# Layer step with feed-forwards, RWKV recurrence, memory attention and pooling

A Trainium2 kernel in Tile, and a series of changes to it. Each change is traced through the code, then its result is given.

The kernel carries 256 prompt tokens and 8 sample tokens as NT = 264 columns through a first FFN, a mixing stage and a second FFN. Weights stream through `nxt`, which splits each raw block into a float32r high part on ACT and a remainder on DVE; `mm3` then accumulates three products in PSUM. Side work such as `attn_prompt`, `attn_sample`, `tri_gen`, `chain_gen` and `sample_gen` is written as generators, and `run_due` places a slice of each one that is due into the code at every tick. SBUF tiles share slots by tag, for example ten `c4k` slots and three `kc` slots. A tile's slot is passed on when all accesses to it are done, and data dependencies between engines are ordered by generated semaphores.

## The inputs

The reference program's inputs, by name, type and shape:

~~~text
x_prompt: float32 [1, 256, 2048]
x_sample: float32 [8, 1, 2048]
mem_prompt: float32 [1, 256, 2048]
cache_mem_k: float32 [1, 8, 256, 4, 128]
cache_mem_v: float32 [1, 8, 256, 4, 128]
state_wkv: float32 [1, 8, 16, 64, 64]
state_shift: float32 [1, 8, 1, 3360]
state_pool: float32 [1, 8, 15, 512]
ffn1_norm_g: float32 [1, 2048]
ffn1_w_gate: float32 [1, 2048, 5504]
ffn1_w_up: float32 [1, 2048, 5504]
ffn1_w_down: float32 [1, 5504, 2048]
mix_norm_g: float32 [1, 2048]
w_in: float32 [1, 2048, 10528]
pool_group_w: float32 [1, 4, 128, 128]
pool_scale: float32 [1, 512]
pool_out: float32 [1, 512, 2048]
rwkv_mu: float32 [1, 3360]
rwkv_w0: float32 [1, 1024]
rwkv_w_up: float32 [1, 64, 1024]
rwkv_a0: float32 [1, 1024]
rwkv_a_up: float32 [1, 64, 1024]
rwkv_g_up: float32 [1, 160, 1024]
rwkv_k_k: float32 [1, 1024]
rwkv_k_a: float32 [1, 1024]
rwkv_r_k: float32 [1, 16, 64]
rwkv_ln_g: float32 [1, 1024]
rwkv_ln_b: float32 [1, 1024]
rwkv_out: float32 [1, 1024, 2048]
mem_norm_g: float32 [1, 2048]
w_mem_k: float32 [1, 2048, 512]
w_mem_v: float32 [1, 2048, 512]
xattn_out: float32 [1, 512, 2048]
w_o: float32 [1, 2048, 2048]
ffn2_norm_g: float32 [1, 2048]
ffn2_w_gate: float32 [1, 2048, 5504]
ffn2_w_up: float32 [1, 2048, 5504]
ffn2_w_down: float32 [1, 5504, 2048]
final_norm_g: float32 [2048]
~~~

## The kernel

This version passes the check below. Parts that the changes do not touch are left out, as marked.

~~~python
import math
from contextlib import ExitStack
import concourse.bass as bass
import concourse.tile as tile
from concourse import mybir
from concourse.masks import make_identity
from concourse._compat import with_exitstack
F32 = mybir.dt.float32
F32R = mybir.dt.float32r
AF = mybir.ActivationFunctionType
ALU = mybir.AluOpType
AX = mybir.AxisListType
P = 128
D = 2048
SEQ = 256
NB = 8
NT = SEQ + NB
FF = 5504
NF = FF // P
KD = D // P
PW = 512
RW = 1024
HEADS = 16
NFT = RW // P
RPW = 3360
XW = 512
NM = 256
ZP, ZR, ZQ, ZG = 0, 512, 3872, 4384
CH = 64
NCH = SEQ // CH
RMS_EPS = 1e-6
GN_EPS = 64e-5
DECAY = math.exp(-0.5)
ATT_SCALE = 128 ** -0.5
WIN = (2, 4, 8, 16)
HK = 1024
GATE_AHEAD = 3
LOOK = 3
FIRST = tuple((k, k + 2) for k in range(0, 16, 2))
NF1 = 2
MEM_AT = 7
MEM_END = 9
PAIR = 2 * NT + 48
@with_exitstack
def step_kernel(ctx: ExitStack, tc: tile.TileContext, I, O):
    nc = tc.nc
    PE, ACT, DVE, POOL, SP = nc.tensor, nc.scalar, nc.vector, nc.gpsimd, nc.sync
    PSUM = bass.MemoryType.PSUM
    DRAM = bass.MemoryType.DRAM
    cst = ctx.enter_context(tc.tile_pool(name="cst", bufs=1))
    wp = ctx.enter_context(tc.tile_pool(name="wp", bufs=LOOK + 1))
    xp = ctx.enter_context(tc.tile_pool(name="xp", bufs=1))
    pacc = ctx.enter_context(tc.tile_pool(name="pacc", bufs=4, space=PSUM))
    pms = ctx.enter_context(tc.tile_pool(name="pms", bufs=4, space=PSUM))
    dr = ctx.enter_context(tc.tile_pool(name="dr", bufs=1, space=DRAM))
    uid = [0]
    def nm(s):
        uid[0] += 1
        return f"{s}_{uid[0]}"
    def sb(pool, shape, tag, dt=F32, bufs=None):
        kw = {} if bufs is None else {"bufs": bufs}
        return pool.tile(shape, dt, tag=tag, name=nm(tag), **kw)
    def ps(shape=(P, 512)):
        return pms.tile(list(shape), F32, tag="ps", name=nm("ps"))
    def acc_tile():
        return pacc.tile([P, 512], F32, tag="acc", name=nm("acc"))
    def pool_ctx(name, side=None):
        kw = {} if side is None else {"side": side}
        cm = tc.tile_pool(name=name, bufs=1, reuse_waits="tile", **kw)
        return cm
    ident = sb(cst, [P, P], "ident")
    ones = sb(cst, [P, P], "ones")
    DVE.memset(ones, 1.0)
    make_identity(nc, ident)
    warm = ps()
    def wake(n):
        for _ in range(n):
            PE.matmul(warm[:, 0:P], lhsT=ones, rhs=ones, start=True, stop=True)
    wake(6)
    blk = sb(cst, [P, P], "blk")
    POOL.memset(blk, 0.0)
    POOL.memset(blk[0:64, 0:64], 1.0)
    POOL.memset(blk[64:128, 64:128], 1.0)
    mask = sb(cst, [P, P], "mask")
    mtmp = sb(wp, [P, HK], "whi", F32)[:, 0:P]
    for dst, base in ((mask, 0), (mtmp, 64)):
        for c0, cmp in ((0, ALU.is_gt), (64, ALU.is_ge)):
            POOL.affine_select(out=dst[:, c0:c0 + 64], in_=ones[:, 0:64], compare_op=cmp,
                               fill=0.0, base=base, pattern=[[1, 64]], channel_multiplier=-1)
    POOL.tensor_copy(out=mask[64:128, :], in_=mtmp[64:128, :])
    eps_rms = sb(cst, [P, 1], "eps_rms")
    DVE.memset(eps_rms, RMS_EPS)
    tbl = sb(cst, [P, 1], "tbl")
    ACT.activation(tbl, eps_rms, AF.Sqrt)
    eps_gn = sb(cst, [P, 1], "eps_gn")
    DVE.memset(eps_gn, GN_EPS)
    bdec = sb(cst, [P, 1], "bdec")
# ... lines 98 to 101 left out
    def flat(a):
        return a[0]
    win = flat(I["w_in"])
    specs = []
    def half16(name, w, c0, m):
        for k0 in (0, 8):
            specs.append((name, w, k0, 8, c0, m))
    def mem_specs():
        for nme in ("w_mem_k", "w_mem_v"):
            for k0 in range(0, 16, 2):
                specs.append((nme, flat(I[nme]), k0, 2, 0, 512))
# ... lines 113 to 156 left out
    def emit_load(i):
        name, w, k0, n, c0, m = specs[i]
        raw = wp.tile([P, HK], F32, tag="raw", name=f"raw{i}")
# ... lines 160 to 165 left out
        hi = wp.tile([P, HK], F32R, tag="whi", name=f"whi{i}")
        ACT.activation(hi[:, :n * m], raw[:, :n * m], AF.Copy)
        lo = wp.tile([P, HK], F32R, tag="wlo", name=f"wlo{i}")
        DVE.tensor_tensor(out=lo[:, :n * m], in0=raw[:, :n * m], in1=hi[:, :n * m].bitcast(F32), op=ALU.subtract)
        loaded[i] = (hi[:, :n * m].rearrange("p (j c) -> p j c", c=m),
                     lo[:, :n * m].rearrange("p (j c) -> p j c", c=m))
    def spawn(gen, wait=0):
        tasks.append([state["t"] + wait + (not state["in"]), gen])
    def later(wait, fn, *args):
        def g():
            fn(*args)
            return
            yield
        spawn(g(), wait)
    def run_due():
        for t in list(tasks):
            if t[0] <= state["t"]:
                state["in"] = True
                try:
                    t[0] = state["t"] + (next(t[1]) or 1)
                except StopIteration:
                    tasks.remove(t)
                state["in"] = False
    def tick():
        state["t"] += 1
        run_due()
    def drain():
        while tasks:
            tick()
    def nxt(name):
        i = state["i"]
        assert specs[i][0] == name, (specs[i][0], name)
        while state["l"] <= min(i + state["look"], len(specs) - 1):
            emit_load(state["l"])
            state["l"] += 1
        state["i"] = i + 1
        loaded.pop(i - LOOK - 1, None)
        tick()
        return loaded[i][0], loaded[i][1], specs[i][3]
    def mm3(out, wh, wl, xh, xl, first, last):
        PE.matmul(out, lhsT=wh, rhs=xh, start=first, stop=False)
        PE.matmul(out, lhsT=wh, rhs=xl, start=False, stop=False)
        PE.matmul(out, lhsT=wl, rhs=xh, start=False, stop=last)
    def proj(name, nk, xs, m=P):
        acc = acc_tile()
        k = 0
        while k < nk:
            wh, wl, n = nxt(name)
            for j in range(n):
                xh, xl = xs[k]
                mm3(acc[:m, :NT], wh[:, j, :], wl[:, j, :], xh, xl, k == 0, k == nk - 1)
                k += 1
        return acc
    nstate = {}
    def norm_begin():
        nstate["xs"] = []
        nstate["sq"] = sb(xp, [P, NT], "sqs")
    def xtile(d):
        t = sb(xp, [P, PAIR if d < KD - 1 else 2 * NT], f"x{d}", F32R)
        return t[:, 0:NT], t[:, NT:2 * NT]
    def split(dst_pool, src, tag, scale=None, shape=(P, NT)):
        hi = sb(dst_pool, list(shape), tag + "h", F32R)
        lo = sb(dst_pool, list(shape), tag + "l", F32R)
        split_into(hi, lo, src, scale)
        return hi, lo
    def split_into(hi, lo, src, scale=None):
        if scale is None:
            ACT.activation(hi, src, AF.Copy)
            DVE.tensor_tensor(out=lo, in0=src, in1=hi.bitcast(F32), op=ALU.subtract)
        else:
            ACT.activation(hi, src, AF.Identity, scale=scale)
            DVE.scalar_tensor_tensor(out=lo, in0=src, scalar=scale, in1=hi.bitcast(F32),
                                     op0=ALU.mult, op1=ALU.subtract)
    def sq_acc(ht, d):
        sq = nstate["sq"]
        if d == 0:
            ACT.activation(sq, ht, AF.Square)
        else:
            t = sb(xp, [P, NT], "sqt", bufs=2)
            ACT.activation(t, ht, AF.Square)
            POOL.tensor_tensor(out=sq, in0=sq, in1=t, op=ALU.add)
    def norm_tile(ht, d, gcol):
        hi, lo = xtile(d)
        split_into(hi, lo, ht, gcol)
        nstate["xs"].append((hi, lo))
        sq_acc(ht, d)
    def refine(r, x, t):
        DVE.tensor_tensor(out=t, in0=x, in1=r, op=ALU.mult)
        DVE.scalar_tensor_tensor(out=t, in0=t, scalar=-0.5, in1=r, op0=ALU.mult, op1=ALU.mult)
        DVE.scalar_tensor_tensor(out=r, in0=t, scalar=1.5, in1=r, op0=ALU.add, op1=ALU.mult)
    def rsqrt(r, x, t):
        ACT.activation(t, x, AF.Sqrt)
        DVE.reciprocal(r, t)
        refine(r, x, t)
    def norm_end(wait=1):
        rstd = sb(xp, [P, NT], "rstd")
        def fin(sq):
            p = ps()
            PE.matmul(p[:, :NT], lhsT=ones, rhs=sq, start=True, stop=True)
            DVE.tensor_scalar(out=sq, in0=p[:, :NT], scalar1=1.0 / D, scalar2=RMS_EPS, op0=ALU.mult, op1=ALU.add)
            t = sb(xp, [P, NT], "sqt", bufs=2)
            rsqrt(rstd, sq, t)
        later(wait, fin, nstate["sq"])
        return nstate["xs"], rstd
    for tag, n, b in (("sqs", NT, 1), ("rstd", NT, 1), ("sqt", NT, 2), ("fsd", 6, 1), ("frs", 6, 1)):
        sb(xp, [P, n], tag, bufs=b)
    xpair = [xtile(d) for d in range(KD)]
    def dt_(name, shape):
        return dr.tile(list(shape), F32, tag=name, name=name)
    KT_d = dt_("KT_d", [P, 4, NM])
    V_d = dt_("V_d", [NM, XW])
    h_d = dt_("h_d", [KD, P, NT])
    m_d = dt_("m_d", [KD, P, NT])
    bv_d = dt_("bv_d", [NFT, P, NT])
    AR_d = dt_("AR_d", [NCH, P, RW])
    BK_d = dt_("BK_d", [NCH, P, RW])
    VT_d = dt_("VT_d", [NCH, CH, RW])
    U_d = dt_("U_d", [HEADS * NCH, 2, 32, 32])
    W_d = dt_("W_d", [HEADS * NCH, 2, 32, 32])
# ... lines 285 to 295 left out
    def x_load(c):
        csl = slice(FIRST[c][0] * P, FIRST[c][1] * P)
        for i in range(2):
            SP.dma_start(out=xv[i][:, csl], in_=I["x_prompt"][0, i * P:(i + 1) * P, csl])
# ... lines 300 to 342 left out
    def col(name, j=0):
        c = cols[name] + j
        return vec[:, c:c + 1]
    def vectors():
        for i in range(2):
            p = ps()
            n = gsz[i]
            PE.transpose(p[:, :n], vst[i][:n, :], ident[:n, :n])
            DVE.tensor_copy(out=vec[:, gsz[0] * i:gsz[0] * i + n], in_=p[:, :n])
        for dst, src in ((w0h, "rwkv_w0"), (a0h, "rwkv_a0"), (kah, "rwkv_k_a")):
            DVE.tensor_scalar_mul(out=dst, in0=vec[:, cols[src]:cols[src] + 8], scalar1=0.5)
        DVE.tensor_scalar(out=ka1, in0=kah, scalar1=-1.0, scalar2=1.0, op0=ALU.mult, op1=ALU.add)
    h = []
    norm_begin()
    def x_tile(j):
        p = ps()
        for i in range(2):
            PE.transpose(p[:, i * P:(i + 1) * P], xv[i][:, j * P:(j + 1) * P], ident)
        PE.transpose(p[:, SEQ:NT], xsm[:, j * P:(j + 1) * P], ident[:NB, :NB])
        ht = sb(hp, [P, NT], f"h{j}")
        hi, lo = xpair[j]
        split_into(hi, lo, p[:, :NT], g1v[:, j:j + 1])
        (ACT.copy if j % 4 == 3 else DVE.tensor_copy)(out=ht, in_=p[:, :NT])
        nstate["xs"].append((hi, lo))
        h.append(ht)
    NC1 = len(FIRST)
    xsq = sb(st, [P, 2 * NC1 + 1], "xsq")
    xjunk = sb(st, [P, 512], "xjunk", mybir.dt.bfloat16)
    def x_squares(c):
        k0, k1 = FIRST[c]
        for i in range(2):
            ACT.activation(xjunk[:, :(k1 - k0) * P], xv[i][:, k0 * P:k1 * P], AF.Square,
                           accum_out=xsq[:, NC1 * i + c:NC1 * i + c + 1])
    def x_rstd(rstd):
        xs2 = sb(st, [P, P], "xs2")
        SP.dma_start(out=xs2, in_=I["x_sample"].rearrange("b o (s c) -> (b o s) c", c=P))
# ... lines 379 to 397 left out
        DVE.tensor_copy(out=rstd, in_=p[:, :NT])
    def first_tiles(rstd):
        x_tile(0)
        x_tile(1)
# ... lines 402 to 423 left out
    def mem_prep():
# ... lines 425 to 452 left out
        for j in range(14):
            PE.transpose(p[:, j * NB:(j + 1) * NB], ssr[:, j * P:(j + 1) * P], ident[:NB, :NB])
        DVE.tensor_copy(out=sst[:, 0:14, :], in_=p[:, :14 * NB].rearrange("p (j b) -> p j b", b=NB))
        yield 1
        for j in range(KD):
            p = ps()
            for i in range(2):
                PE.transpose(p[:, i * P:(i + 1) * P], mt[i][:, j * P:(j + 1) * P], ident)
            mx.append(split(st, p[:, :NM], f"m{j}", col("mem_norm_g", j), (P, NM)))
            if j == 3:
                ssr = sb(st, [NB, 14 * P], "ssr")
                SP.dma_start(out=ssr[:, 0:RPW - 14 * P], in_=I["state_shift"][0, :, 0, 14 * P:RPW])
            if j % 2:
                yield 1
        p = ps()
        for j in range(14, 27):
            w = 32 if j == 26 else P
            PE.transpose(p[:w, (j - 14) * NB:(j - 13) * NB], ssr[:, (j - 14) * P:(j - 14) * P + w], ident[:NB, :NB])
        DVE.tensor_copy(out=sst[:, 14:26, :], in_=p[:, :12 * NB].rearrange("p (j b) -> p j b", b=NB))
        DVE.tensor_copy(out=sst[0:32, 26, :], in_=p[0:32, 12 * NB:13 * NB])
    def mem_proj():
        for vi, nme in enumerate(("w_mem_k", "w_mem_v")):
            accs = [acc_tile() for _ in range(2)]
            for u in range(8):
                wh, wl, n = nxt(nme)
                for j in range(n):
                    k = 2 * u + j
                    for i in range(2):
                        xh = mx[k][0][:, i * P:(i + 1) * P]
                        xl = mx[k][1][:, i * P:(i + 1) * P]
                        PE.matmul(accs[i], lhsT=xh, rhs=wh[:, j, :], start=k == 0, stop=False)
                        PE.matmul(accs[i], lhsT=xh, rhs=wl[:, j, :], start=False, stop=False)
                        PE.matmul(accs[i], lhsT=xl, rhs=wh[:, j, :], start=False, stop=k == 15)
            kv = [sb(st, [P, XW], f"kv{i}", bufs=2) for i in range(2)]
            for i in range(2):
                (ACT.copy if i else DVE.tensor_copy)(out=kv[i], in_=accs[i])
                SP.dma_start(out=O[2 + vi][0, 0, i * P:(i + 1) * P].rearrange("m h d -> m (h d)"), in_=kv[i])
                if vi == 1:
                    SP.dma_start(out=V_d[i * P:(i + 1) * P, :], in_=kv[i])
            if vi == 0:
                later(1, key_tr, kv)
    def key_tr(kv):
        ktt = sb(st, [P, 4, NM], "ktt")
        for hh in range(0, 4, 2):
            p = ps()
            for q in range(2):
                for i in range(2):
                    PE.transpose(p[:, q * NM + i * P:q * NM + (i + 1) * P],
                                 kv[i][:, (hh + q) * P:(hh + q + 1) * P], ident)
            DVE.tensor_copy(out=ktt[:, hh:hh + 2, :], in_=p.rearrange("p (q m) -> p q m", q=2))
        SP.dma_start(out=KT_d, in_=ktt)
    def ffn(pre, h, xs, rstd, done, pool, tpool, first=None, hook=None):
        gs = [None] * NF
        def glu_a(ag):
            t1 = sb(tpool, [P, NT], "t1", bufs=2)
            DVE.tensor_tensor(out=t1, in0=ag[:, :NT], in1=rstd, op=ALU.mult)
            s1 = sb(tpool, [P, NT], "s1", bufs=2)
            ACT.activation(s1, t1, AF.Sigmoid)
            POOL.tensor_tensor(out=t1, in0=t1, in1=rstd, op=ALU.mult)
            POOL.tensor_tensor(out=s1, in0=s1, in1=t1, op=ALU.mult)
            return s1
        def glu_b(f, s1, au):
            g = sb(tpool, [P, NT], "g", bufs=2)
            DVE.tensor_tensor(out=g, in0=au[:, :NT], in1=s1, op=ALU.mult)
            gs[f] = split(pool(f), g, f"g{f}")
# ... lines 518 to 531 left out
    def hook1(f):
        nonlocal st, stcm
        if f == MEM_AT:
            mem_proj()
        if f == MEM_END:
            drain()
            stcm.__exit__(None, None, None)
            pools["cm"] = pool_ctx("f1b")
            pools["b"] = pools["cm"].__enter__()
# ... lines 541 to 547 left out
    def done1(d):
        if d == 0:
            norm_begin()
        norm_tile(h[d], d, col("mix_norm_g", d))
        SP.dma_start(out=h_d[d], in_=h[d])
# ... lines 553 to 561 left out
    M = sb(Mp, [P, HEADS * NCH, P], "M")
# ... lines 563 to 565 left out
    PC = sb(mp, [P, NFT, NCH], "PC")
# ... lines 567 to 573 left out
    oh = [sb(mp, [P, NT], f"oh{j}", F32R) for j in range(4)]
    ol = [sb(mp, [P, NT], f"ol{j}", F32R) for j in range(4)]
    def softmax(p, n, tag):
        mxv = sb(ew, [P, 1], "smx", bufs=2)
        DVE.tensor_reduce(out=mxv[:n], in_=p, axis=AX.X, op=ALU.max)
        nmx = sb(ew, [P, 1], "snm", bufs=2)
        DVE.tensor_scalar_mul(out=nmx[:n], in0=mxv[:n], scalar1=-ATT_SCALE)
        pr = sb(ew, [P, NM], tag, bufs=2 if tag == "pr" else 1)
        sm = sb(ew, [P, 1], "ssm", bufs=2)
        ACT.activation(pr[:n], p, AF.Exp, bias=nmx[:n], scale=ATT_SCALE, accum_out=sm[:n])
        rv = sb(ew, [P, 1], "srv", bufs=2)
        DVE.reciprocal(rv[:n], sm[:n])
        DVE.tensor_scalar_mul(out=pr[:n], in0=pr[:n], scalar1=rv[:n])
        return pr
    KT = sb(ew, [P, 4, NM], "KT")
    SP.dma_start(out=KT, in_=KT_d)
    V = sb(ew, [P, 2, XW], "V")
    SP.dma_start(out=V, in_=V_d.rearrange("(i p) c -> p i c", p=P))
    def attn_prompt():
        for hh in range(4):
            PT = sb(ew, [P, 2, SEQ], "PT")
            prs = []
            for tt in range(2):
                p = ps()
                PE.matmul(p[:, :NM], lhsT=qT[hh][:, tt * P:(tt + 1) * P], rhs=KT[:, hh, :], start=True, stop=True)
                prs.append(softmax(p[:, :NM], P, "pr"))
                yield 1
            yield 2
            for i in range(2):
                p = ps()
                for tt in range(2):
                    PE.transpose(p[:, tt * P:(tt + 1) * P], prs[tt][:, i * P:(i + 1) * P], ident)
                ACT.activation(PT[:, i, :], p[:, :SEQ], AF.Copy)
            yield 1
            p = ps()
            for i in range(2):
                PE.matmul(p[:, :SEQ], lhsT=V[:, i, hh * P:(hh + 1) * P], rhs=PT[:, i, :], start=i == 0, stop=i == 1)
            split_into(oh[hh][:, :SEQ], ol[hh][:, :SEQ], p[:, :SEQ])
            yield 1
    def attn_sample():
# ... lines 614 to 623 left out
        for b in range(0, NB, 2):
            SP.dma_start(out=qb[:, b:b + 2, :],
                         in_=qs_d[b:b + 2, :].rearrange("b (o x) -> o b x", o=1).broadcast_to([P, 2, XW]))
        def load_k(b):
            kc = sb(ew, [P, 2, XW], "kc", bufs=3)
            SP.dma_start(out=kc, in_=I["cache_mem_k"][0, b].rearrange("(i p) h d -> p i (h d)", p=P))
            kcs.append(kc)
        for b in range(3):
            load_k(b)
        yield 3
        for b in range(NB):
            POOL.tensor_tensor(out=kcs[b], in0=kcs[b], in1=qb[:, b, :].unsqueeze(1).broadcast_to([P, 2, XW]),
                               op=ALU.mult)
            yield 1
            DVE.tensor_reduce(out=sc[:, :, b * 4:(b + 1) * 4],
                              in_=kcs[b].rearrange("p i (h d) -> p i h d", h=4), axis=AX.X, op=ALU.add)
            if b + 3 < NB:
                load_k(b + 3)
            yield 2
        yield 2
        p = ps()
        for i in range(2):
            PE.transpose(p[0:32, i * P:(i + 1) * P], sc[:, i, :], ident)
        pr = softmax(p[0:32, :NM], 32, "prs")
        yield 3
        p = ps()
        for i in range(2):
            PE.transpose(p[:, i * 32:(i + 1) * 32], pr[0:32, i * P:(i + 1) * P], ident[0:32, 0:32])
        prT = sb(ew, [P, 2, NB * 32], "spT")
        POOL.memset(prT, 0.0)
# ... lines 654 to 658 left out
        def load(u):
            i, b = u // 2 % 2, 4 * (u // 4) + 2 * (u % 2)
            vc = sb(ew, [P, 2, XW], "kc", bufs=3)
            SP.dma_start(out=vc, in_=I["cache_mem_v"][0, b:b + 2, i * P:(i + 1) * P].rearrange("b p h d -> p b (h d)"))
            vcs.append(vc)
# ... lines 664 to 694 left out
    def pool_state():
        p = ps()
        for g in range(4):
            PE.transpose(p[:, g * 120:(g + 1) * 120], spr[:, g * P:(g + 1) * P], ident[:120, :120])
        DVE.tensor_copy(out=spT, in_=p[:, :480].rearrange("p (g x) -> p g x", g=4))
# ... lines 700 to 702 left out
    pl = []
    def pool_mix(gw, pooled, g):
        p = ps()
        PE.matmul(p[:, :NT], lhsT=gw, rhs=pooled, start=True, stop=True)
        pl.append(split(mp, p[:, :NT], f"pl{g}", col("pool_scale", g)))
    for g in range(4):
# ... lines 709 to 716 left out
        S = z
        sh = 1
        while sh < w:
# ... lines 720 to 723 left out
            S = S2
            sh *= 2
        ssum = sb(ew, [P, NB], "ssum")
        DVE.tensor_reduce(out=ssum, in_=spT[:, g, :].rearrange("p (b r) -> p b r", r=15)[:, :, 16 - w:15],
                          axis=AX.X, op=ALU.add)
        DVE.tensor_tensor(out=S[:, 15 + SEQ:], in0=ssum, in1=z[:, 15 + SEQ:], op=ALU.add)
        pooled = sb(ew, [P, NT], ("xk", "xr")[g % 2])
        DVE.scalar_tensor_tensor(out=pooled, in0=S[:, 15:], scalar=1.0 / w, in1=z[:, 15:],
                                 op0=ALU.mult, op1=ALU.subtract)
        pf = sb(ew, [P, 16], "pf")
        DVE.tensor_tensor(out=pf[:, :w - 1], in0=S[:, 15:15 + w - 1], in1=rcnt[:, :w - 1], op=ALU.mult)
        DVE.tensor_tensor(out=pooled[:, :w - 1], in0=pf[:, :w - 1], in1=z[:, 15:15 + w - 1], op=ALU.subtract)
        later(7, pool_mix, gw, pooled, g)
    def pool_rows():
        p = ps()
        for g in range(4):
            PE.transpose(p[0:23, g * P:(g + 1) * P], zpl[:, g, :], ident)
        zpo = sb(ew, [23, PW], "BKt")
        ACT.activation(zpo, p[0:23, :], AF.Copy)
        SP.dma_start(out=O[6][0, 0], in_=zpo[0:15, :])
        SP.dma_start(out=O[9][0, :, 14, :], in_=zpo[15:23, :])
    later(4, pool_rows)
    def zmix(acc, m, idx, tag, out=None):
        z = sb(ew, [P, 15 + NT], "zt", bufs=2)
        POOL.memset(z[:m, 0:1], 0.0)
        DVE.tensor_tensor(out=z[:m, 1:1 + NT], in0=acc[:m, :NT], in1=rstd[:m], op=ALU.mult)
        POOL.tensor_copy(out=zlast[:m, idx, :], in_=z[:m, SEQ:SEQ + 9])
        df = sb(ew, [P, 15 + NT], "diff", bufs=2)
        POOL.tensor_tensor(out=df[:m, 0:SEQ], in0=z[:m, 0:SEQ], in1=z[:m, 1:1 + SEQ], op=ALU.subtract)
        POOL.tensor_tensor(out=df[:m, SEQ:NT], in0=sst[:m, idx, :], in1=z[:m, 1 + SEQ:1 + NT], op=ALU.subtract)
        x = sb(ew, [P, NT], tag) if out is None else out
        DVE.scalar_tensor_tensor(out=x[:m], in0=df[:m, 0:NT], scalar=col("rwkv_mu", idx)[:m],
                                 in1=z[:m, 1:1 + NT], op0=ALU.mult, op1=ALU.add)
        return x
# ... lines 758 to 767 left out
    def load_lw(ft):
        fs = slice(ft * P, (ft + 1) * P)
        lw = sb(ew, [P, P], "lw", bufs=2)
        SP.dma_start(out=lw[0:64, :], in_=I["rwkv_w_up"][0, :, fs])
        SP.dma_start(out=lw[64:128, :], in_=I["rwkv_a_up"][0, :, fs])
        lws[ft] = lw
# ... lines 774 to 796 left out
    def key_mix(v, ft, acc):
        xk = v["xk"] = zmix(acc, P, 8 + ft, "xk")
        sq = v["sq"] = sb(ew, [P, NT], "sq")
        ACT.activation(sq, xk, AF.Square, scale=col("rwkv_k_k", ft))
    def key_norm(v, ft):
        p = ps()
        PE.matmul(p[:, :NT], lhsT=blk, rhs=v["sq"], start=True, stop=True)
        sq, xk, km = v["sq"], v["xk"], v["km"]
        DVE.tensor_scalar(out=sq, in0=p[:, :NT], scalar1=1e-24, scalar2=None, op0=ALU.max)
        kk = v["kk"] = sb(ew, [P, NT], "kk")
        t = sb(ew, [P, NT], "rk")
        rsqrt(kk, sq, t)
        DVE.scalar_tensor_tensor(out=kk, in0=xk, scalar=col("rwkv_k_k", ft), in1=kk, op0=ALU.mult, op1=ALU.mult)
        POOL.tensor_tensor(out=km, in0=km, in1=xk, op=ALU.mult)
        POOL.tensor_tensor(out=v["ta"], in0=kk, in1=v["ta"], op=ALU.mult)
    def recv_mix(v, ft, acc):
        fs = slice(ft * P, (ft + 1) * P)
        kk, km, bb, Pt, iP = v["kk"], v["km"], v["ta"], v["Pt"], v["iP"]
        xr = v["xr"] = zmix(acc, P, ft, "xr")
        rk = v["rk"] = sb(ew, [P, NT], "rk")
        DVE.scalar_tensor_tensor(out=rk, in0=xr, scalar=col("rwkv_r_k", ft), in1=km, op0=ALU.mult, op1=ALU.mult)
        AR = v["AR"] = sb(ew, [P, 4, NM], "KT").rearrange("p h m -> p (h m)")[:, 0:NCH * P].rearrange("p (c x) -> p c x", c=NCH)
        DVE.scalar_tensor_tensor(out=AR[:, :, 0:CH], in0=c3(kk), scalar=-1.0, in1=Pt[:, :, 0:CH],
                                 op0=ALU.mult, op1=ALU.mult)
        POOL.tensor_tensor(out=AR[:, :, CH:], in0=c3(xr), in1=Pt[:, :, 1:], op=ALU.mult)
        BK = v["BK"] = sb(ew, [P, NCH, P], "BK")
        POOL.tensor_tensor(out=BK[:, :, 0:CH], in0=c3(bb), in1=iP, op=ALU.mult)
        POOL.tensor_tensor(out=BK[:, :, CH:], in0=c3(km), in1=iP, op=ALU.mult)
        SP.dma_start(out=AR_d[:, :, fs].rearrange("c p x -> p c x"), in_=AR)
        for q, src in enumerate((v["wd"], kk, bb, km, xr, v["xv"])):
            POOL.tensor_copy(out=Qs[:, ft, q * NB:(q + 1) * NB], in_=src[:, SEQ:NT])
    def build_m(v, ft):
        fs = slice(ft * P, (ft + 1) * P)
        AR, BK = v["AR"], v["BK"]
        p = ps()
# ... lines 832 to 855 left out
    def value_tr(v, ft):
        fs = slice(ft * P, (ft + 1) * P)
        p = ps()
        for c in range(NCH):
            PE.transpose(p[0:CH, c * P:(c + 1) * P], v["xv"][:, c * CH:(c + 1) * CH], ident)
        Vt = sb(ew, [P, 2, XW], "V")[0:CH, 0, :].rearrange("p (c x) -> p c x", c=NCH)
        ACT.activation(Vt, p[0:CH, :].rearrange("p (c t) -> p c t", c=NCH), AF.Copy)
        SP.dma_start(out=VT_d[:, :, fs].rearrange("c p x -> p c x"), in_=Vt)
# ... lines 864 to 878 left out
    rp, s2cm, yT = None, None, None
    def c4(dt=F32):
        return sb(rp, [P, 1024], "c4k", dt, bufs=10)
    def shift_out():
# ... lines 883 to 896 left out
    def tri_gen():
        v32 = lambda t: t.rearrange("p (a t) -> p a t", t=32)
        U = v32(c4())
        SP.dma_start(out=U, in_=U_d.rearrange("q e s t -> (q e) s t"))
        Wf = c4()
        W = v32(Wf)
# ... lines 903 to 907 left out
        for t in range(1, 32):
            DVE.tensor_tensor(out=tmp[:, 0:t, 0:t], in0=W[:, 0:t, 0:t],
                              in1=U[:, 0:t, t].unsqueeze(1).broadcast_to([P, t, t]), op=ALU.mult)
            DVE.tensor_reduce(out=W[:, 0:t, t], in_=tmp[:, 0:t, 0:t], axis=AX.X, op=ALU.add)
            cost += 2 * t * t + 130
            if cost > 1300:
                cost = 0
                yield 1
        SP.dma_start(out=W_d.rearrange("q e s t -> (q e) s t"), in_=W)
        spawn(sample_gen())
        W1s = []
        for hf in range(2):
            qs_ = slice(32 * hf, 32 * hf + 32)
            W1 = c4()[0:32]
            SP.dma_start(out=v32(W1), in_=W_d[qs_, 0].rearrange("q s t -> s q t"))
            SP.dma_start(out=M[32:64, qs_, 32:64], in_=W_d[qs_, 1].rearrange("q s t -> s q t"))
            W1s.append(W1)
        yield 5
        T1s = []
        for hf in range(2):
            T1 = c4()[0:32]
            DVE.transpose(out=T1, in_=W1s[hf])
            T1s.append(v32(T1))
            yield 1
        for hf in range(2):
            ACT.copy(out=M[0:32, 32 * hf:32 * hf + 32, 0:32], in_=v32(W1s[hf]))
        yield 3
        for hf in range(2):
            T1 = T1s[hf]
            G = v32(c4())
            for b in range(2):
                p = ps()
                for j in range(16):
                    PE.matmul(p[0:32, j * 32:(j + 1) * 32], lhsT=M[0:32, 32 * hf + 16 * b + j, 32:64],
                              rhs=T1[:, 16 * b + j, :], start=True, stop=True)
                ACT.activation(G[32:64, b * 16:(b + 1) * 16, :],
                               p[0:32, :].rearrange("p (q t) -> p q t", q=16), AF.Copy)
                yield 1
            for b in range(2):
# ... lines 947 to 949 left out
                    PE.matmul(p[0:32, j * 32:(j + 1) * 32], lhsT=G[32:64, 16 * b + j, :],
                              rhs=M[32:64, q0 + j, 32:64], start=True, stop=True)
                DVE.tensor_copy(out=M[0:32, q0:q0 + 16, 32:64],
                                in_=p[0:32, :].rearrange("p (q t) -> p q t", q=16))
                yield
    def chain_gen():
        ST = [c4().rearrange("p (f e v) -> p f e v", f=NFT, e=2) for _ in range(2)]
        for t in ST:
            POOL.memset(t.rearrange("p f e v -> p (f e v)"), 0.0)
        So = None
        ins = {}
        def chunk_load(c):
            SAV = c4().rearrange("p (h v) -> p h v", h=HEADS)
            SP.dma_start(out=SAV[64:128].rearrange("p h v -> p (h v)"), in_=VT_d[c])
            ACT.activation(SAV[0:64].rearrange("p h v -> p (h v)"), ident[0:64, 0:1].broadcast_to([64, 1024]),
                           AF.Copy, scale=0.0)
            BKc = c4().rearrange("p (h v) -> p h v", h=HEADS)
            SP.dma_start(out=BKc.rearrange("p h v -> p (h v)"), in_=BK_d[c])
            ARc = None
            if c > 0:
                ARc = c4().rearrange("p (f v) -> p f v", f=NFT)
                SP.dma_start(out=ARc.rearrange("p f v -> p (f v)"), in_=AR_d[c])
            ins[c] = (SAV, BKc, ARc)
        chunk_load(0)
        yield 3
        for c in range(NCH):
            SAV, BKc, ARc = ins.pop(c)
            X = c4()[0:64].rearrange("p (f e v) -> p f e v", f=NFT, e=2)
            p = ps()
            p3 = p.rearrange("p (f v) -> p f v", f=NFT)
            if c > 0:
                for ft in range(NFT):
                    for e in range(2):
                        PE.matmul(p3[e * 64:e * 64 + 64, ft], lhsT=ARc[:, ft, 0:CH], rhs=So[:, ft, e], start=ft == 0,
                                  stop=False, skip_group_check=True)
            for ft in range(NFT):
                for e in range(2):
                    hh = 2 * ft + e
                    PE.matmul(p3[e * 64:e * 64 + 64, ft], lhsT=M[:, hh * NCH + c, 0:CH], rhs=SAV[:, hh, :],
                              start=c == 0, stop=True, skip_group_check=True)
            for e in range(2):
                (ACT.copy if e else DVE.tensor_copy)(out=X[:, :, e, :], in_=p3[e * 64:e * 64 + 64])
            yield 3
            p = ps()
            p3 = p.rearrange("p (f v) -> p f v", f=NFT)
            for ft in range(NFT):
                for e in range(2):
                    hh = 2 * ft + e
                    PE.matmul(p3[e * 64:e * 64 + 64, ft], lhsT=M[0:64, hh * NCH + c, 0:CH], rhs=X[:, ft, e],
                              start=True, stop=True)
            SA = SAV[0:64].rearrange("p (f e) v -> p f e v", e=2)
            for e in range(2):
                (ACT.copy if e else DVE.tensor_copy)(out=SA[:, :, e, :], in_=p3[e * 64:e * 64 + 64])
            if c + 1 < NCH:
                chunk_load(c + 1)
            yield 2
            p = ps()
            for hh in range(HEADS):
                ft, e = hh // 2, (hh % 2) * 64
                PE.matmul(p[e:e + 64, ft * 64:(ft + 1) * 64], lhsT=BKc[:, hh, :], rhs=SAV[:, hh, :],
                          start=True, stop=True)
            p3 = p.rearrange("p (f v) -> p f v", f=NFT)
            Sn = ST[c % 2]
            for e in range(2):
                es = slice(e * 64, e * 64 + 64)
                pc = PC[es, :, c:c + 1].broadcast_to([64, NFT, 64])
                if c > 0:
                    DVE.tensor_tensor(out=Sn[es, :, e, :], in0=p3[es], in1=So[es, :, e, :], op=ALU.add)
                    DVE.tensor_tensor(out=Sn[es, :, e, :], in0=Sn[es, :, e, :], in1=pc, op=ALU.mult)
                else:
                    DVE.tensor_tensor(out=Sn[es, :, e, :], in0=p3[es], in1=pc, op=ALU.mult)
            yield 2
            p = ps()
            if c > 0:
                for ft in range(NFT):
                    for e in range(2):
                        PE.matmul(p[e * 64:e * 64 + 64, ft * 64:(ft + 1) * 64], lhsT=So[:, ft, e], rhs=ARc[:, ft, CH:],
                                  start=ft == 0, stop=False, skip_group_check=True)
            for ft in range(NFT):
                for e in range(2):
                    hh = 2 * ft + e
                    PE.matmul(p[e * 64:e * 64 + 64, ft * 64:(ft + 1) * 64], lhsT=SAV[:, hh, :],
                              rhs=M[:, hh * NCH + c, CH:], start=c == 0, stop=True, skip_group_check=True)
            ACT.activation(yT[:, :, c * CH:(c + 1) * CH], p.rearrange("p (f v) -> p f v", f=NFT), AF.Copy)
            So = Sn
            yield
        wko = c4()[:, 0:512].rearrange("p (f k) -> p f k", f=NFT)
        for b in range(2):
            p = ps()
            for j in range(4):
                PE.transpose(p[:, j * P:(j + 1) * P], So[:, b * 4 + j].rearrange("p e v -> p (e v)"), ident)
            pv = p.rearrange("p (f e k) -> p f e k", f=4, e=2)
            for e in range(2):
                es = slice(e * 64, e * 64 + 64)
                ACT.activation(wko[es, b * 4:b * 4 + 4, :], pv[es, :, e, :], AF.Copy)
        for e in range(2):
            SP.dma_start(out=O[4][0, 0].rearrange("(f e) v k -> e v f k", e=2)[e],
                           in_=wko[e * 64:e * 64 + 64])
        yield
    def sample_gen():
        qt = c4()[0:48]
        for b in range(2):
            p = ps()
            for j in range(4):
                PE.transpose(p[0:48, j * P:(j + 1) * P], Qs[:, b * 4 + j, :], ident)
            ACT.activation(qt[:, b * 512:(b + 1) * 512], p[0:48, :], AF.Copy)
        SP.dma_start(out=Q_d, in_=qt)
        SQ = sb(mp, [P, NFT, 48], "Qs").rearrange("p f x -> p (f x)").rearrange("p (q i) -> p q i", q=6)
        SP.dma_start(out=SQ, in_=Q_d.rearrange("(q b) (h i) -> (b h) q i", q=6, h=HEADS))
        ys = sb(mp, [P, NT], "qT3")[:, 0:64]
        yield
        IB = 8
        sw = I["state_wkv"][0].rearrange("b h i j -> (b h) i j")
        so = O[7][0].rearrange("b h i j -> (b h) i j")
        def bj(q):
            return SQ[:, q, :].unsqueeze(1).broadcast_to([P, IB, 64])
        def load_s(i0):
            t = c4()
            SP.dma_start(out=t[:, 0:512], in_=sw[:, i0:i0 + IB, :].rearrange("p i j -> p (i j)"))
            return [t[:, q * 512:(q + 1) * 512].rearrange("p (i j) -> p i j", j=64) for q in range(2)]
        S, T = load_s(0)
        yield 3
        for i0 in range(0, 64, IB):
            sa = sb(rp, [P, IB], "sa")
            POOL.tensor_tensor(out=T, in0=S, in1=bj(1), op=ALU.mult)
            yield 1
            DVE.tensor_reduce(out=sa, in_=T, axis=AX.X, op=ALU.add)
            POOL.tensor_tensor(out=S, in0=S, in1=bj(0), op=ALU.mult)
            yield 1
            DVE.tensor_tensor(out=T, in0=bj(2), in1=sa.unsqueeze(2).broadcast_to([P, IB, 64]), op=ALU.mult)
            POOL.tensor_tensor(out=S, in0=S, in1=T, op=ALU.subtract)
            yield 1
            DVE.tensor_tensor(out=T, in0=bj(3), in1=SQ[:, 5, i0:i0 + IB].unsqueeze(2).broadcast_to([P, IB, 64]),
                              op=ALU.mult)
            POOL.tensor_tensor(out=S, in0=S, in1=T, op=ALU.add)
            SP.dma_start(out=so[:, i0:i0 + IB, :], in_=S)
            if i0 + IB < 64:
                nxt_st = load_s(i0 + IB)
            yield 1
            POOL.tensor_tensor(out=T, in0=S, in1=bj(4), op=ALU.mult)
            yield 1
            DVE.tensor_reduce(out=ys[:, i0:i0 + IB], in_=T, axis=AX.X, op=ALU.add)
            S, T = nxt_st
        SP.dma_start(out=ys_d.rearrange("b (h i) -> (b h) i", h=HEADS), in_=ys)
        yt = c4()[0:NB]
        SP.dma_start(out=yt, in_=ys_d)
        p = ps()
        for j in range(NFT):
            PE.transpose(p[:, j * NB:(j + 1) * NB], yt[:, j * P:(j + 1) * P], ident[:NB, :NB])
        DVE.tensor_copy(out=yT[:, :, SEQ:NT], in_=p[:, :NFT * NB].rearrange("p (f b) -> p f b", f=NFT))
        yield
    yhl = []
    slots = []
    def y_gen(ft):
        fs = slice(ft * P, (ft + 1) * P)
        yb = c4()
        bv, yc, yq, g1 = (yb[:, 0:NT], yb[:, NT:2 * NT], yb[:, 2 * NT:3 * NT], yb[:, 3 * NT:3 * NT + P])
        SP.dma_start(out=g1, in_=I["rwkv_g_up"][0, 0:P, fs])
        g2 = sb(mp, [P, NT], f"qT{ft % 3}")[0:32, 0:P]
        SP.dma_start(out=g2, in_=I["rwkv_g_up"][0, P:160, fs])
        SP.dma_start(out=bv, in_=bv_d[ft])
        y = yT[:, ft, :]
        p = ps()
        PE.matmul(p[:, :NT], lhsT=blk, rhs=y, start=True, stop=True)
        DVE.scalar_tensor_tensor(out=yc, in0=p[:, :NT], scalar=-1.0 / 64, in1=y, op0=ALU.mult, op1=ALU.add)
        ACT.activation(yq, yc, AF.Square)
        yield 1
        p = ps()
        PE.matmul(p[:, :NT], lhsT=blk, rhs=yq, start=True, stop=True)
        DVE.tensor_scalar(out=yq, in0=p[:, :NT], scalar1=1.0 / 64, scalar2=GN_EPS, op0=ALU.mult, op1=ALU.add)
        rs = sb(xp, [P, NT], "sqt", bufs=2)
        rt = sb(xp, [P, NT], "sqt", bufs=2)
# ... lines 1122 to 1154 left out
    def gate(b, d):
        acc = proj(("zg", b, d), KD, xs)
        t = sb(mp, [P, NT], "gt", bufs=GATE_AHEAD + 1)
        DVE.tensor_tensor(out=t, in0=acc[:, :NT], in1=rstd, op=ALU.mult)
        ACT.activation(t, t, AF.Sigmoid)
        return t
# ... lines 1161 to 1211 left out
    for d in range(KD):
        acc = proj(("wo", d), KD, mrg)
        DVE.tensor_tensor(out=h[d], in0=h[d], in1=acc[:, :NT], op=ALU.add)
        norm_tile(h[d], d, col("ffn2_norm_g", d))
    xs, rstd = norm_end()
    mhcm.__exit__(None, None, None)
    fcm = pool_ctx("f2")
    fp = fcm.__enter__()
    Y = []
    sb(fp, [P, 8], "shift")
    hgs = sb(fp, [P, KD, NB], "hgs")
    sql = sb(fp, [P, NT], "sql")
    def done2(d):
        if d == 0:
            norm_begin()
        if d == KD - 1:
            ACT.activation(sql, h[d], AF.Square)
        else:
            sq_acc(h[d], d)
        hg = sb(fp, [P, SEQ], "t1", bufs=2)
        ACT.activation(hg, h[d][:, :SEQ], AF.Identity, scale=col("final_norm_g", d))
        DVE.tensor_scalar_mul(out=hgs[:, d, :], in0=h[d][:, SEQ:NT], scalar1=col("final_norm_g", d))
        later(1, out_tr, hg, d)
    def out_tr(hg, d):
        p = ps()
        for i in range(2):
            PE.transpose(p[:, i * P:(i + 1) * P], hg[:, i * P:(i + 1) * P], ident)
        y0 = sb(xp, [P, PAIR if d < KD - 1 else 2 * NT], f"x{d}")
        ACT.activation(y0[:, :SEQ], p[:, :SEQ], AF.Copy)
        Y.append(y0)
        if d == KD - 2:
            ACT.activation(tbl, nstate["sq"][:, 0:1], AF.Sqrt)
    ffn("ffn2", h, xs, rstd, done2, lambda f: fp, fp)
    drain()
    sq = nstate["sq"]
    sqr = []
    for t in (sq, sql):
        r8 = sb(fp, [P, KD, NB], "r8", bufs=2)
        DVE.tensor_copy(out=r8, in_=t[:, SEQ:NT].unsqueeze(1).broadcast_to([P, KD, NB]))
        sqr.append(r8.rearrange("p d b -> p (d b)"))
# ... lines 1252 to 1284 left out
_INS = ['x_prompt', 'x_sample', 'mem_prompt', 'cache_mem_k', 'cache_mem_v', 'state_wkv', 'state_shift', 'state_pool',
# ... lines 1286 to 1291 left out
_OUTS = [((1, 256, 2048), 'float32'), ((8, 1, 2048), 'float32'),
# ... lines 1293 to 1295 left out
def kernel(**inputs):
# ... lines 1297 to 1303 left out
    for name in _INS:
        a = _np.ascontiguousarray(inputs[name])
        arrays[f"in_{name}_dram"] = a
        ins[name] = nc.dram_tensor(f"in_{name}_dram", a.shape, _mybir.dt.from_np(a.dtype), kind="ExternalInput").ap()
    for i, (shape, dtype) in enumerate(_OUTS):
        dt = _mybir.dt.from_np(_np.dtype(dtype))
        outs.append(nc.dram_tensor(f"out_{i}_dram", shape, dt, kind="ExternalOutput").ap())
# ... lines 1311 to 1315 left out
~~~

## The check

Each version is built for the chip and then run in the instruction-level simulator with its race detector on. The run must end, and the outputs must be finite and agree with the reference within bounds. A version can fail by a data race (a PSUM bank conflict among them), a semaphore race, a deadlock, NaN or inf, wrong values, a read of memory that it has not written, or a refusal by the build. The simulator fills memory that was never written with NaN and refuses most reads of bytes that still belong to an earlier tile. Tile gives a tile its slot at its first write; tiles of one tag take their slots in the order in which the code first writes them, while other ready work may be reordered; a deadlock over slots is found when the kernel is built.

## Change 1, to the kernel above

This one passes the check and is taken as given; a later change starts from it.

~~~diff
--- before.py
+++ after.py
@@ -40,7 +40,6 @@
 NF1 = 2
 MEM_AT = 7
 MEM_END = 9
-PAIR = 2 * NT + 48
 @with_exitstack
 def step_kernel(ctx: ExitStack, tc: tile.TileContext, I, O):
     nc = tc.nc
@@ -82,7 +81,7 @@
     POOL.memset(blk[0:64, 0:64], 1.0)
     POOL.memset(blk[64:128, 64:128], 1.0)
     mask = sb(cst, [P, P], "mask")
-    mtmp = sb(wp, [P, HK], "whi", F32)[:, 0:P]
+    mtmp = sb(cst, [P, P], "mtmp")
     for dst, base in ((mask, 0), (mtmp, 64)):
         for c0, cmp in ((0, ALU.is_gt), (64, ALU.is_ge)):
             POOL.affine_select(out=dst[:, c0:c0 + 64], in_=ones[:, 0:64], compare_op=cmp,
@@ -220,9 +219,6 @@
     def norm_begin():
         nstate["xs"] = []
         nstate["sq"] = sb(xp, [P, NT], "sqs")
-    def xtile(d):
-        t = sb(xp, [P, PAIR if d < KD - 1 else 2 * NT], f"x{d}", F32R)
-        return t[:, 0:NT], t[:, NT:2 * NT]
     def split(dst_pool, src, tag, scale=None, shape=(P, NT)):
         hi = sb(dst_pool, list(shape), tag + "h", F32R)
         lo = sb(dst_pool, list(shape), tag + "l", F32R)
@@ -245,9 +241,7 @@
             ACT.activation(t, ht, AF.Square)
             POOL.tensor_tensor(out=sq, in0=sq, in1=t, op=ALU.add)
     def norm_tile(ht, d, gcol):
-        hi, lo = xtile(d)
-        split_into(hi, lo, ht, gcol)
-        nstate["xs"].append((hi, lo))
+        nstate["xs"].append(split(xp, ht, f"x{d}", gcol))
         sq_acc(ht, d)
     def refine(r, x, t):
         DVE.tensor_tensor(out=t, in0=x, in1=r, op=ALU.mult)
@@ -267,9 +261,6 @@
             rsqrt(rstd, sq, t)
         later(wait, fin, nstate["sq"])
         return nstate["xs"], rstd
-    for tag, n, b in (("sqs", NT, 1), ("rstd", NT, 1), ("sqt", NT, 2), ("fsd", 6, 1), ("frs", 6, 1)):
-        sb(xp, [P, n], tag, bufs=b)
-    xpair = [xtile(d) for d in range(KD)]
     def dt_(name, shape):
         return dr.tile(list(shape), F32, tag=name, name=name)
     KT_d = dt_("KT_d", [P, 4, NM])
@@ -360,7 +351,8 @@
             PE.transpose(p[:, i * P:(i + 1) * P], xv[i][:, j * P:(j + 1) * P], ident)
         PE.transpose(p[:, SEQ:NT], xsm[:, j * P:(j + 1) * P], ident[:NB, :NB])
         ht = sb(hp, [P, NT], f"h{j}")
-        hi, lo = xpair[j]
+        hi = sb(xp, [P, NT], f"x{j}h", F32R)
+        lo = sb(xp, [P, NT], f"x{j}l", F32R)
         split_into(hi, lo, p[:, :NT], g1v[:, j:j + 1])
         (ACT.copy if j % 4 == 3 else DVE.tensor_copy)(out=ht, in_=p[:, :NT])
         nstate["xs"].append((hi, lo))
@@ -639,7 +631,7 @@
                               in_=kcs[b].rearrange("p i (h d) -> p i h d", h=4), axis=AX.X, op=ALU.add)
             if b + 3 < NB:
                 load_k(b + 3)
-            yield 2
+            yield 1
         yield 2
         p = ps()
         for i in range(2):
@@ -733,7 +725,7 @@
         pf = sb(ew, [P, 16], "pf")
         DVE.tensor_tensor(out=pf[:, :w - 1], in0=S[:, 15:15 + w - 1], in1=rcnt[:, :w - 1], op=ALU.mult)
         DVE.tensor_tensor(out=pooled[:, :w - 1], in0=pf[:, :w - 1], in1=z[:, 15:15 + w - 1], op=ALU.subtract)
-        later(7, pool_mix, gw, pooled, g)
+        later(5, pool_mix, gw, pooled, g)
     def pool_rows():
         p = ps()
         for g in range(4):
@@ -815,7 +807,7 @@
         xr = v["xr"] = zmix(acc, P, ft, "xr")
         rk = v["rk"] = sb(ew, [P, NT], "rk")
         DVE.scalar_tensor_tensor(out=rk, in0=xr, scalar=col("rwkv_r_k", ft), in1=km, op0=ALU.mult, op1=ALU.mult)
-        AR = v["AR"] = sb(ew, [P, 4, NM], "KT").rearrange("p h m -> p (h m)")[:, 0:NCH * P].rearrange("p (c x) -> p c x", c=NCH)
+        AR = v["AR"] = sb(ew, [P, NCH, P], "AR")
         DVE.scalar_tensor_tensor(out=AR[:, :, 0:CH], in0=c3(kk), scalar=-1.0, in1=Pt[:, :, 0:CH],
                                  op0=ALU.mult, op1=ALU.mult)
         POOL.tensor_tensor(out=AR[:, :, CH:], in0=c3(xr), in1=Pt[:, :, 1:], op=ALU.mult)
@@ -914,7 +906,6 @@
                 cost = 0
                 yield 1
         SP.dma_start(out=W_d.rearrange("q e s t -> (q e) s t"), in_=W)
-        spawn(sample_gen())
         W1s = []
         for hf in range(2):
             qs_ = slice(32 * hf, 32 * hf + 32)
@@ -922,7 +913,7 @@
             SP.dma_start(out=v32(W1), in_=W_d[qs_, 0].rearrange("q s t -> s q t"))
             SP.dma_start(out=M[32:64, qs_, 32:64], in_=W_d[qs_, 1].rearrange("q s t -> s q t"))
             W1s.append(W1)
-        yield 5
+        yield 4
         T1s = []
         for hf in range(2):
             T1 = c4()[0:32]
@@ -931,7 +922,8 @@
             yield 1
         for hf in range(2):
             ACT.copy(out=M[0:32, 32 * hf:32 * hf + 32, 0:32], in_=v32(W1s[hf]))
-        yield 3
+        spawn(sample_gen())
+        yield 2
         for hf in range(2):
             T1 = T1s[hf]
             G = v32(c4())
@@ -989,7 +981,7 @@
                               start=c == 0, stop=True, skip_group_check=True)
             for e in range(2):
                 (ACT.copy if e else DVE.tensor_copy)(out=X[:, :, e, :], in_=p3[e * 64:e * 64 + 64])
-            yield 3
+            yield 2
             p = ps()
             p3 = p.rearrange("p (f v) -> p f v", f=NFT)
             for ft in range(NFT):
@@ -1054,9 +1046,9 @@
                 PE.transpose(p[0:48, j * P:(j + 1) * P], Qs[:, b * 4 + j, :], ident)
             ACT.activation(qt[:, b * 512:(b + 1) * 512], p[0:48, :], AF.Copy)
         SP.dma_start(out=Q_d, in_=qt)
-        SQ = sb(mp, [P, NFT, 48], "Qs").rearrange("p f x -> p (f x)").rearrange("p (q i) -> p q i", q=6)
+        SQ = sb(rp, [P, 6, 64], "SQ")
         SP.dma_start(out=SQ, in_=Q_d.rearrange("(q b) (h i) -> (b h) q i", q=6, h=HEADS))
-        ys = sb(mp, [P, NT], "qT3")[:, 0:64]
+        ys = sb(rp, [P, 64], "ys")
         yield
         IB = 8
         sw = I["state_wkv"][0].rearrange("b h i j -> (b h) i j")
@@ -1105,7 +1097,7 @@
         yb = c4()
         bv, yc, yq, g1 = (yb[:, 0:NT], yb[:, NT:2 * NT], yb[:, 2 * NT:3 * NT], yb[:, 3 * NT:3 * NT + P])
         SP.dma_start(out=g1, in_=I["rwkv_g_up"][0, 0:P, fs])
-        g2 = sb(mp, [P, NT], f"qT{ft % 3}")[0:32, 0:P]
+        g2 = sb(mp, [P, NT], f"qT{ft % 4}")[0:32, 0:P]
         SP.dma_start(out=g2, in_=I["rwkv_g_up"][0, P:160, fs])
         SP.dma_start(out=bv, in_=bv_d[ft])
         y = yT[:, ft, :]
@@ -1218,7 +1210,6 @@
     fcm = pool_ctx("f2")
     fp = fcm.__enter__()
     Y = []
-    sb(fp, [P, 8], "shift")
     hgs = sb(fp, [P, KD, NB], "hgs")
     sql = sb(fp, [P, NT], "sql")
     def done2(d):
@@ -1236,7 +1227,7 @@
         p = ps()
         for i in range(2):
             PE.transpose(p[:, i * P:(i + 1) * P], hg[:, i * P:(i + 1) * P], ident)
-        y0 = sb(xp, [P, PAIR if d < KD - 1 else 2 * NT], f"x{d}")
+        y0 = sb(xp, [P, NT], f"x{d}h")
         ACT.activation(y0[:, :SEQ], p[:, :SEQ], AF.Copy)
         Y.append(y0)
         if d == KD - 2:
~~~

## Change 2, to the kernel above

~~~diff
--- before.py
+++ after.py
@@ -922,7 +922,7 @@
             SP.dma_start(out=v32(W1), in_=W_d[qs_, 0].rearrange("q s t -> s q t"))
             SP.dma_start(out=M[32:64, qs_, 32:64], in_=W_d[qs_, 1].rearrange("q s t -> s q t"))
             W1s.append(W1)
-        yield 5
+        yield 4
         T1s = []
         for hf in range(2):
             T1 = c4()[0:32]
@@ -931,7 +931,8 @@
             yield 1
         for hf in range(2):
             ACT.copy(out=M[0:32, 32 * hf:32 * hf + 32, 0:32], in_=v32(W1s[hf]))
-        yield 3
+        spawn(sample_gen())
+        yield 2
         for hf in range(2):
             T1 = T1s[hf]
             G = v32(c4())
~~~

The change shortens two yields in tri_gen and adds a spawn(sample_gen()) after the ACT.copy into M, beside the one after the write of W_d. Two things are to be checked: whether Qs still belongs to its original tile at every PE.transpose of it in sample_gen, and whether the ten c4k slots are released in an order that serves every c4() call.

`sample_gen` now runs twice. Call T the tick at which `tri_gen` writes `W_d`. The first generator runs at T+1; after `yield 4` and two `yield 1` the new spawn starts the second at T+7. Its eight `PE.transpose` calls read the original `Qs`, which therefore stays live until they finish, and only then does the first `SQ` take the "Qs" slot. The transposes read the right tile. `pool_ctx` opens pools with `bufs=1` and the call adds none, so the second `SQ` waits for the first generator's last `bj(4)` read, at `i0` = 56.

The first generator writes `sa` at T+6, T+11 and T+16, the second at T+12. Tiles of one tag are first written in code order, so the first generator's `sa` at `i0` = 16 stands behind the second's at `i0` = 0. That one reduces a product with `bj(1)` of the second `SQ`, which waits for the first generator to reach 56.

Stalled there, the loops hold or want 6 + 8 = 14 `load_s` tiles against ten `c4k` slots. None of these is released, and the build finds a deadlock.

Verdict: it deadlocks.

Result: the version deadlocked.

~~~text
DeadlockException: Deadlock detected!
Tile qT0_1227_16714 (needed by I-16715, InstDMACopy from kernel.py::1110) is waiting for a slot of tag 'qT0' of pool 'mx' (bufs=1); all of that tag's slots are held by qT0_1197_16438.
Tile qT1_1238_16814 (needed by I-16815, InstDMACopy from kernel.py::1110) is waiting for a slot of tag 'qT1' of pool 'mx' (bufs=1); all of that tag's slots are held by qT1_1204_16523.
Tile qT2_1248_16907 (needed by I-16908, InstDMACopy from kernel.py::1110) is waiting for a slot of tag 'qT2' of pool 'mx' (bufs=1); all of that tag's slots are held by qT2_1217_16621.
Tile Qs_1050_14050 (needed by I-14051, InstDMACopy from kernel.py::1059) is waiting for a slot of tag 'Qs' of pool 'mx' (bufs=1); all of that tag's slots are held by Qs_1030_13814.
[cut]
~~~

## Change 3, to the kernel above

~~~diff
--- before.py
+++ after.py
@@ -583,7 +583,7 @@
         ACT.activation(pr[:n], p, AF.Exp, bias=nmx[:n], scale=ATT_SCALE, accum_out=sm[:n])
         rv = sb(ew, [P, 1], "srv", bufs=2)
         DVE.reciprocal(rv[:n], sm[:n])
-        DVE.tensor_scalar_mul(out=pr[:n], in0=pr[:n], scalar1=rv[:n])
+        ACT.activation(pr[:n], pr[:n], AF.Copy, scale=rv[:n])
         return pr
     KT = sb(ew, [P, 4, NM], "KT")
     SP.dma_start(out=KT, in_=KT_d)
@@ -632,8 +632,8 @@
             load_k(b)
         yield 3
         for b in range(NB):
-            POOL.tensor_tensor(out=kcs[b], in0=kcs[b], in1=qb[:, b, :].unsqueeze(1).broadcast_to([P, 2, XW]),
-                               op=ALU.mult)
+            DVE.tensor_tensor(out=kcs[b], in0=kcs[b], in1=qb[:, b, :].unsqueeze(1).broadcast_to([P, 2, XW]),
+                              op=ALU.mult)
             yield 1
             DVE.tensor_reduce(out=sc[:, :, b * 4:(b + 1) * 4],
                               in_=kcs[b].rearrange("p i (h d) -> p i h d", h=4), axis=AX.X, op=ALU.add)
@@ -914,15 +914,15 @@
                 cost = 0
                 yield 1
         SP.dma_start(out=W_d.rearrange("q e s t -> (q e) s t"), in_=W)
-        spawn(sample_gen())
         W1s = []
+        yield 2
         for hf in range(2):
             qs_ = slice(32 * hf, 32 * hf + 32)
             W1 = c4()[0:32]
             SP.dma_start(out=v32(W1), in_=W_d[qs_, 0].rearrange("q s t -> s q t"))
             SP.dma_start(out=M[32:64, qs_, 32:64], in_=W_d[qs_, 1].rearrange("q s t -> s q t"))
             W1s.append(W1)
-        yield 5
+        yield 3
         T1s = []
         for hf in range(2):
             T1 = c4()[0:32]
@@ -931,6 +931,7 @@
             yield 1
         for hf in range(2):
             ACT.copy(out=M[0:32, 32 * hf:32 * hf + 32, 0:32], in_=v32(W1s[hf]))
+        spawn(sample_gen())
         yield 3
         for hf in range(2):
             T1 = T1s[hf]
@@ -953,9 +954,8 @@
                                 in_=p[0:32, :].rearrange("p (q t) -> p q t", q=16))
                 yield
     def chain_gen():
-        ST = [c4().rearrange("p (f e v) -> p f e v", f=NFT, e=2) for _ in range(2)]
-        for t in ST:
-            POOL.memset(t.rearrange("p f e v -> p (f e v)"), 0.0)
+        stt = c4()
+        ST = [stt[:, i * 512:(i + 1) * 512].rearrange("p (f v) -> p f v", f=NFT) for i in range(2)]
         So = None
         ins = {}
         def chunk_load(c):
@@ -980,7 +980,8 @@
             if c > 0:
                 for ft in range(NFT):
                     for e in range(2):
-                        PE.matmul(p3[e * 64:e * 64 + 64, ft], lhsT=ARc[:, ft, 0:CH], rhs=So[:, ft, e], start=ft == 0,
+                        es = slice(e * 64, e * 64 + 64)
+                        PE.matmul(p3[es, ft], lhsT=ARc[es, ft, 0:CH], rhs=So[es, ft], start=ft == 0,
                                   stop=False, skip_group_check=True)
             for ft in range(NFT):
                 for e in range(2):
@@ -1010,20 +1011,19 @@
                           start=True, stop=True)
             p3 = p.rearrange("p (f v) -> p f v", f=NFT)
             Sn = ST[c % 2]
-            for e in range(2):
-                es = slice(e * 64, e * 64 + 64)
-                pc = PC[es, :, c:c + 1].broadcast_to([64, NFT, 64])
-                if c > 0:
-                    DVE.tensor_tensor(out=Sn[es, :, e, :], in0=p3[es], in1=So[es, :, e, :], op=ALU.add)
-                    DVE.tensor_tensor(out=Sn[es, :, e, :], in0=Sn[es, :, e, :], in1=pc, op=ALU.mult)
-                else:
-                    DVE.tensor_tensor(out=Sn[es, :, e, :], in0=p3[es], in1=pc, op=ALU.mult)
+            pc = PC[:, :, c:c + 1].broadcast_to([P, NFT, 64])
+            if c > 0:
+                DVE.tensor_tensor(out=Sn, in0=p3, in1=So, op=ALU.add)
+                DVE.tensor_tensor(out=Sn, in0=Sn, in1=pc, op=ALU.mult)
+            else:
+                DVE.tensor_tensor(out=Sn, in0=p3, in1=pc, op=ALU.mult)
             yield 2
             p = ps()
             if c > 0:
                 for ft in range(NFT):
                     for e in range(2):
-                        PE.matmul(p[e * 64:e * 64 + 64, ft * 64:(ft + 1) * 64], lhsT=So[:, ft, e], rhs=ARc[:, ft, CH:],
+                        es = slice(e * 64, e * 64 + 64)
+                        PE.matmul(p[es, ft * 64:(ft + 1) * 64], lhsT=So[es, ft], rhs=ARc[es, ft, CH:],
                                   start=ft == 0, stop=False, skip_group_check=True)
             for ft in range(NFT):
                 for e in range(2):
@@ -1033,18 +1033,15 @@
             ACT.activation(yT[:, :, c * CH:(c + 1) * CH], p.rearrange("p (f v) -> p f v", f=NFT), AF.Copy)
             So = Sn
             yield
-        wko = c4()[:, 0:512].rearrange("p (f k) -> p f k", f=NFT)
-        for b in range(2):
-            p = ps()
-            for j in range(4):
-                PE.transpose(p[:, j * P:(j + 1) * P], So[:, b * 4 + j].rearrange("p e v -> p (e v)"), ident)
-            pv = p.rearrange("p (f e k) -> p f e k", f=4, e=2)
-            for e in range(2):
-                es = slice(e * 64, e * 64 + 64)
-                ACT.activation(wko[es, b * 4:b * 4 + 4, :], pv[es, :, e, :], AF.Copy)
-        for e in range(2):
-            SP.dma_start(out=O[4][0, 0].rearrange("(f e) v k -> e v f k", e=2)[e],
-                           in_=wko[e * 64:e * 64 + 64])
+        wko = c4()[:, 0:512]
+        p = ps()
+        for j in range(4):
+            PE.transpose(p[:, j * P:(j + 1) * P], So[:, 2 * j:2 * j + 2].rearrange("p f v -> p (f v)"), ident)
+        ACT.activation(wko, p, AF.Copy)
+        w4 = wko.rearrange("p (j e k) -> p j e k", j=4, e=2)
+        for q in range(4):
+            SP.dma_start(out=O[4][0, 0].rearrange("(j q) v k -> q v j k", q=4)[q],
+                         in_=w4[q // 2 * 64:q // 2 * 64 + 64, :, q % 2, :])
         yield
     def sample_gen():
         qt = c4()[0:48]
~~~

The change moves the softmax scaling to ACT and the key product to DVE, spawns sample_gen later, and packs both chain states into one c4k tile without zero padding. Two things are to be checked: whether contracting So and ARc over es alone gives each head its full product, and whether the four DMAs from w4 put each head at its place in O[4].

The update matmul writes `p[e:e + 64, ft * 64:(ft + 1) * 64]` where this `e` is 64·(hh % 2). With e as 0 or 1 from here on, rows `es` of block `ft` thus hold head 2·ft + e, and sixteen 64 × 64 blocks fill all 128 rows and 512 columns, so `Sn` is written whole at c = 0 before any read of `So`. The old code multiplied `ARc[:, ft]` by a state that was nonzero in rows `es` only; the 64 dropped terms were products with the zeros of `POOL.memset`. The two values of e write partitions 0–63 and 64–127. By the Trainium skill's "PSUM — Partial Sum Buffer", `start=ft == 0` clears only the quadrants written, so neither half clears the other's bits.

`So[:, 2 * j:2 * j + 2]` has rows (e, k) and columns (f, v). Its transpose puts row f·64 + v, column j·128 + e·64 + k into `p`, for head 2·(2j + f) + e = 4j + 2f + e. DMA q reads f = `q // 2` and e = `q % 2`, which is head 4j + q, exactly what "(j q)" names. Four DMAs of four heads write all 16.

Verdict: it passes the check.

Result: the version passed the check.

## Change 4, on top of change 1

~~~diff
--- before.py
+++ after.py
@@ -451,17 +451,8 @@
             for i in range(2):
                 PE.transpose(p[:, i * P:(i + 1) * P], mt[i][:, j * P:(j + 1) * P], ident)
             mx.append(split(st, p[:, :NM], f"m{j}", col("mem_norm_g", j), (P, NM)))
-            if j == 3:
-                ssr = sb(st, [NB, 14 * P], "ssr")
-                SP.dma_start(out=ssr[:, 0:RPW - 14 * P], in_=I["state_shift"][0, :, 0, 14 * P:RPW])
             if j % 2:
                 yield 1
-        p = ps()
-        for j in range(14, 27):
-            w = 32 if j == 26 else P
-            PE.transpose(p[:w, (j - 14) * NB:(j - 13) * NB], ssr[:, (j - 14) * P:(j - 14) * P + w], ident[:NB, :NB])
-        DVE.tensor_copy(out=sst[:, 14:26, :], in_=p[:, :12 * NB].rearrange("p (j b) -> p j b", b=NB))
-        DVE.tensor_copy(out=sst[0:32, 26, :], in_=p[0:32, 12 * NB:13 * NB])
     def mem_proj():
         for vi, nme in enumerate(("w_mem_k", "w_mem_v")):
             accs = [acc_tile() for _ in range(2)]
~~~

The change removes from mem_prep the second load of ssr, its transposes and the two copies into sst that followed them. Two things are to be checked: whether mx still receives all its KD pairs before mem_proj reads them, and whether every column of sst that zmix reads as sst[:m, idx, :] is written beforehand.

The loop over `KD` still calls `mx.append` once per j, sixteen times, and its `if j % 2:` yields stay. The removed `j == 3` lines held no yield, so the appends keep their ticks. `mem_proj` reads `mx[k]` with k = 2 * u + j from 0 to 15, and all sixteen pairs exist.

`sst` is indexed by groups of 128 channels. RPW = 3360 is 26 · 128 + 32, so the groups run from 0 to 26, the last with 32 rows. The copy that stays writes `sst[:, 0:14, :]`, groups 0 to 13. The two removed copies wrote `sst[:, 14:26, :]` and `sst[0:32, 26, :]`, which is every remaining group.

`zmix` reads `sst[:m, idx, :]` in its `POOL.tensor_tensor` into `df[:m, SEQ:NT]`. `key_mix` passes `8 + ft`; with NFT = 8 that covers 8 to 15, so at ft = 6 and ft = 7 it reads groups 14 and 15. No copy has filled them, and the subtraction reads memory that was never written. The sample tokens would not get their shift state.

Verdict: it reads memory that it has not written, or goes out of bounds.

Result: the version read memory that it had not written, or went out of bounds.

~~~text
RuntimeError: Attempt to read data for sbuf tensor sst_26_163 (id: 28) accessed memory that's uninitialized
~~~
